# A change to a kernel

A Trainium2 kernel in raw Bass. Each change is traced through the code before it is run; then its result is given, and at the end why.

## The inputs

From the reference program:

~~~python
D_MODEL = 1024
BATCH = 1
SEQ = 1024
DEPTH = 1
CTX_LEN = 256
GRID_W = 64
EXPAND = 2
D_INNER = EXPAND * D_MODEL
D_FOURIER = D_INNER // 4
FOURIER_GROUP = 64
N_FOURIER_GROUPS = D_FOURIER // FOURIER_GROUP
D_SSD = D_INNER - D_FOURIER
SSD_HEAD_DIM = 64
N_SSD_HEADS = D_SSD // SSD_HEAD_DIM
N_BC_GROUPS = 4
HEADS_PER_GROUP = N_SSD_HEADS // N_BC_GROUPS
D_STATE = 128
CONV_K = 3
CONV_CH = D_SSD + 2 * N_BC_GROUPS * D_STATE
CHUNK = 128
D_PROJ = 2 * D_FOURIER + D_SSD + CONV_CH + 2 * N_SSD_HEADS
PROJ_SPLITS = (D_FOURIER, 2 * D_FOURIER, 2 * D_FOURIER + D_SSD, 2 * D_FOURIER + D_SSD + CONV_CH)
EPS = 1e-6
CHUNK_2 = 64
Q_BLOCK = 128
HEAD_DIM = 64
N_HEADS_FOX = 8
N_HEADS_DSA = 8
IDX_HEADS = 8
IDX_DIM = 64
TOPK_MAX = 256
ROPE_THETA = 10000.0
N_GROUPS = 4
EXPERTS_PER_GROUP = 8
N_EXPERTS = N_GROUPS * EXPERTS_PER_GROUP
TOP_K_INNER = 2
D_EXPERT = 512
W_FOX = N_HEADS_FOX * HEAD_DIM
W_DSA = N_HEADS_DSA * HEAD_DIM
_drawn_inputs = setup_inputs
def setup_inputs(seed=0):
    out = dict(first_inputs(seed))
    for name, value in second_inputs(seed + 1).items():
        if name != "x":
            out[name + "_2"] = value
    return out
def setup_inputs(seed=0):
    import zlib
    import numpy as np
    out = dict(_drawn_inputs(seed))
    spreads = {}
    factors = {'ctx': 8.0,
     'c_ctx': 8.0,
     'norm_w': 2.689,
     'conv_b': 5.427,
     'd_skip': 4.883,
     'ssd_norm_w': 3.558,
     'b_fourier': 8.0,
     'ada_b_2': 3.384,
     'norm1_g_2': 6.25,
     'norm2_g_2': 3.134,
     'b_gate_2': 8.0,
     'qn_fox_2': 8.0,
     'kn_fox_2': 8.0,
     'qn_dsa_2': 8.0,
     'kn_dsa_2': 8.0,
     'router_b_grp_2': 7.9,
     'router_b_exp_2': 8.0}
    for name, (base, spread) in spreads.items():
        noise = np.random.default_rng([zlib.crc32(name.encode()), seed]).standard_normal(out[name].shape)
        drawn = base * np.exp(spread * noise) if base else spread * noise
        out[name] = __import__('jax').numpy.asarray(drawn.astype(out[name].dtype))
    for name, factor in factors.items():
        out[name] = (out[name] * factor).astype(out[name].dtype)
    return out
~~~

## The kernel

This version passes the check below. Parts that the changes do not touch are left out, as marked.

~~~python
import numpy as np
import concourse.bass as bass
from concourse import mybir
from contextlib import ExitStack
F32, R32, I32 = mybir.dt.float32, mybir.dt.float32r, mybir.dt.int32
U32 = mybir.dt.uint32
ALU, ACT, AX = mybir.AluOpType, mybir.ActivationFunctionType, mybir.AxisListType
D, SEQ, CTX, P, KD = 1024, 1024, 256, 128, 8
NT, NC = SEQ // P, CTX // P
TOK = SEQ + CTX
DF, DS, NBC, NST = 512, 1536, 4, 128
NH, HP, HG = 24, 64, 6
# ... lines 13 to 16 left out
C_ID, C_LE, C_GE, C_GT, C_LT, C_ONE = range(6)
COLS2 = 4816
C_FQ, C_FK, C_FV, C_FL, C_DQ, C_DK, C_DV, C_IQ, C_IK, C_IW, C_GF = 0, 512, 1024, 1536, 1544, 2056, 2120, 2184, 2696, 2760, 2768
TOPK, NAH, HD = 256, 8, 64
DONE = -3e38
NE, NG, EG, DE = 32, 4, 8, 512
# ... lines 23 to 30 left out
        self.sem, self.unit, self.n = sem, unit, 0
    def up(self):
        self.n += 1
        return self.sem, self.unit
    def at(self, k):
        assert k > 0
        return self.sem, k * self.unit
    def now(self):
        return self.sem, self.n * self.unit
# ... lines 40 to 42 left out
        self.pe, self.dve, self.act, self.pool, self.sp = nc.tensor, nc.vector, nc.scalar, nc.gpsimd, nc.sync
        self.retired, self.clears = [], 0
        self.arrived, self.cleared = nc.alloc_semaphore("stage_left"), nc.alloc_semaphore("semaphores_cleared")
        self.bank = ctx.enter_context(nc.psum_tensor("banks", [P, 8, 512], F32))
# ... lines 47 to 56 left out
class Stage:
    def __init__(self, core, until=None):
        self.core, self.stack, self.signals = core, ExitStack(), []
        self.until = until or (core.pe, core.dve, core.act, core.pool, core.sp)
    def sb(self, name, shape, dt=F32, **where):
        return self.stack.enter_context(self.core.nc.sbuf_tensor(name, shape, dt, **where))
    def both(self, name, shape, **where):
# ... lines 64 to 66 left out
    def sem(self, name, unit=1):
        s = self.core.nc.alloc_semaphore(name)
        self.signals.append(Signal(s, unit))
        return self.signals[-1]
# ... lines 71 to 78 left out
        core = self.core
# ... lines 80 to 87 left out
def over(ap, axis, n):
    a = ap.unsqueeze(axis)
    shape = list(a.shape)
    shape[axis] = n
    return a.to_broadcast(shape)
# ... lines 93 to 98 left out
def products(pe, out, pairs, start=True, stop=True):
    for n, (a, b) in enumerate(pairs):
        last = pe.matmul(out, a, b, start=start and n == 0, stop=stop and n == len(pairs) - 1)
    return last
def three(ah, al, bh, bl):
    return [(ah, bh), (ah, bl), (al, bh)]
def turns(pe, pairs, ident):
    for o, a in pairs:
        last = pe.transpose(o, a, ident)
    return last
# ... lines 109 to 144 left out
        self.core, self.dram = core, dram
        self.raw = [s.sb(f"w_raw{b}", [P, KD, 256]) for b in range(3)]
        self.raw_in = [s.dma(f"w_raw_in{b}") for b in range(3)]
    def load(self, p, free=None):
        sp, g = self.core.sp, p - self.PIECES
# ... lines 150 to 159 left out
def front(core, dram, tables, cs, taps, ring, hh, hl, split_first):
    pe, dve, act, pool, sp = core.pe, core.dve, core.act, core.pool, core.sp
    mats, eps = tables["mats"], tables["eps"][:, 0:1]
    with Stage(core, (dve, act, pool, sp)) as s:
# ... lines 164 to 170 left out
        squared, rooted, inverted, normed, turned, copied = (s.sem("n_" + k) for k in ("squared", "rooted", "inverted", "normed", "turned", "copied"))
        summed, lined, cols_turned, flat_turned, cols_out, moded = (s.sem("n_" + k) for k in (
# ... lines 173 to 273 left out
        def lows(n):
            n0, m, _, k = parts[n]
# ... lines 276 to 295 left out
        self.core, self.ring = core, ring
        self.all = s.sb("w1", [P, 2, 2, KD, 256], R32)
        self.w = [[self.all[:, b, k] for k in range(2)] for b in range(2)]
        self.halves, self.parted, self.summed = s.sem("w1_high_done"), s.sem("w1_split"), s.sem("xbc_summed")
# ... lines 300 to 306 left out
def project_channels(core, dram, tables, taps, ring, splits, hh, hl, ready):
    pe, dve, act, pool, sp = core.pe, core.dve, core.act, core.pool, core.sp
    ident = tables["mats"][:, C_ID, :]
    w, parted, summed = splits.w, splits.parted, splits.summed
# ... lines 311 to 437 left out
def project_tokens(core, dram, tables, cs, ring, splits, hh, hl, banks_free):
    pe, dve, act, pool, sp = core.pe, core.dve, core.act, core.pool, core.sp
    win = dram["w_in"].rearrange("(k p) n -> p k n", p=P)
    with Stage(core) as s:
# ... lines 442 to 452 left out
        summed, gated, stored = s.sem("z_summed"), s.sem("z_silu_done"), [s.dma(f"z_stored{n}") for n in range(4)]
# ... lines 454 to 492 left out
        def fetch_mod(q):
            w_name, b_name, _, _, at = mods[q]
# ... lines 495 to 519 left out
        def close_mod(q):
            _, _, to, _, at = mods[q]
# ... lines 522 to 573 left out
class Transforms:
    def __init__(self, core, s, dram, tables, t, Xs, xds, H, HB):
        self.core, self.dram, self.tables, self.t, self.Xs, self.xds, self.H, self.HB = core, dram, tables, t, Xs, xds, H, HB
        half, n = SEQ // 2, NT + NC
        self.half = half
# ... lines 579 to 596 left out
        self.z_in, self.closed, self.biased, self.gated, self.stored = s.pair("f_z_in"), s.sem("f_closed"), s.sem("f_biased"), s.sem("f_gated"), s.pair("f_stored")
        self.bias, self.an = s.sb("s_bias", [P, 2 * NH]), s.sb("s_an", [P, 2 * NH])
        self.p, self.q, self.a = (s.sb("s_" + k, [P, n, 2 * NH]) for k in "pqa")
        self.rows_in, self.vec, self.sca, self.cum_summed = s.dma("s_rows_in"), s.sem("s_vec"), s.sem("s_sca"), s.sem("s_cum_summed")
        self.sums_copied, self.sums_stored, self.tables_done = s.sem("s_sums_copied"), s.dma("s_sums_stored"), s.sem("s_tables_done")
        self.back = s.sb("s_Hback", [P, DS])
# ... lines 603 to 608 left out
        sp, dram = self.core.sp, self.dram
# ... lines 610 to 619 left out
        sp, dram = self.core.sp, self.dram
# ... lines 621 to 624 left out
        dve, half, u, even = self.core.dve, self.half, self.u, self.even
# ... lines 626 to 631 left out
        pe, bank = self.core.pe, self.core.bank
# ... lines 633 to 638 left out
        act, dve, bank = self.core.act, self.core.dve, self.core.bank
# ... lines 640 to 642 left out
        pe, act, bank, half = self.core.pe, self.core.act, self.core.bank, self.half
# ... lines 644 to 649 left out
    def mix_tokens(self, j):
        pe, bank, half = self.core.pe, self.core.bank, self.half
# ... lines 652 to 658 left out
        for n in range(2):
            pairs = [(self.AC[:, k, 0, of], self.CS[:, 0, k, half * n:half + n]) for k in range(4)] + [(self.A_mid[:, of], self.edge[:, half * n:half + n])]
# ... lines 661 to 663 left out
        act, bank, b = self.core.act, self.core.bank, 1 + 2 * (j % 2)
# ... lines 665 to 671 left out
        dve, bank, half, A = self.core.dve, self.core.bank, self.half, self.A[j % 2]
# ... lines 673 to 681 left out
        sp = self.core.sp
# ... lines 683 to 687 left out
    def close(self, t):
        pe, bank = self.core.pe, self.core.bank
        if t == 0:
            pe.wait_ge(*self.w_in.at(2))
            pe.wait_ge(*self.out.at(8))
            pe.wait_ge(*self.edges_out.at(1))
        if t >= 4:
            pe.wait_ge(*self.biased.at(t - 3))
        products(pe, bank[:, 1 + t % 4, :], [(self.mT[:, k, P * t:P * t + P], self.wf[:, k, :]) for k in range(4)]).then_inc(*self.closed.up())
# ... lines 697 to 710 left out
        act, dve, vec, sca, p, q, n = self.core.act, self.core.dve, self.vec, self.sca, self.p, self.q, NT + NC
# ... lines 712 to 724 left out
        pe, act, dve, sp, vec, n, bank, mats, a = (self.core.pe, self.core.act, self.core.dve, self.core.sp, self.vec, NT + NC, self.core.bank,
                                                   self.tables["mats"], self.a)
# ... lines 727 to 747 left out
        act, dve, vec, sca, t, p, q, bank = self.core.act, self.core.dve, self.vec, self.sca, self.t, self.p, self.q, self.core.bank
        act.wait_ge(*self.cum_summed.at(1))
        dve.wait_ge(*self.cum_summed.at(1))
        for half in range(2):
# ... lines 752 to 765 left out
        dve.tensor_scalar(t["back"][:], p[:, 0:NT, NH:2 * NH], -1.0, None, ALU.mult).then_inc(*self.tables_done.up())
        dve.wait_ge(*vec.now())
    def load_X(self, k):
        sp, tile = self.core.sp, self.steps[k][0]
# ... lines 770 to 773 left out
        dve, (tile, way, _, _) = self.core.dve, self.steps[k]
# ... lines 775 to 832 left out
def state_space(core, dram, tables):
    pe, dve, act, pool, sp = core.pe, core.dve, core.act, core.pool, core.sp
    mats = tables["mats"]
    with Stage(core) as s:
# ... lines 837 to 851 left out
        M = [[s.sb(f"s_M{b}{w}", [P, HG, P]) for w in range(2)] for b in range(2)]
# ... lines 853 to 857 left out
        rows_in, xb_in, X_in, z_in, stored = s.dma("s_norm_rows_in"), s.pair("s_xb_in"), s.pair("s_X_in"), s.dma("s_z_in"), s.pair("s_mix_stored")
        sums_in = s.pair("s_sums_in")
        cb_summed, cb_done = s.sem("cb_summed"), s.sem("cb_done")
        diffed, E_done, M_done, timed_done, off_summed, scaled, summed, gathered = (s.sem("s_" + k) for k in (
            "diffed", "E_done", "M_done", "timed", "y_off_summed", "y_off_scaled", "y_summed", "y_gathered"))
        skipped, weighed, stepping, stepped = (s.sem("s_" + k) for k in ("skipped", "weighed", "H_summed", "H_stepped"))
        vec, z_used, squared, rooted, gated = (s.sem("s_" + k) for k in ("gate_vec", "z_used", "squared", "rooted", "gated"))
        MASK = (mats[:, C_LE, :], mats[:, C_GE, :])
        N = NBC * NT
# ... lines 867 to 962 left out
        def both(n):
# ... lines 964 to 1062 left out
    def __init__(self, core, s, name, vec, rooted, sq=None):
        self.core, self.vec, self.rooted = core, vec, rooted
# ... lines 1065 to 1067 left out
        dve, act, vec, rooted = self.core.dve, self.core.act, self.vec, self.rooted
# ... lines 1069 to 1076 left out
def close_first(core, dram, tables, hh, hl, hl_raw, rows, spare, look_ahead, ahead, second):
    pe, dve, act, pool, sp = core.pe, core.dve, core.act, core.pool, core.sp
    ident = tables["mats"][:, C_ID, :]
    eps = tables["eps"][:, 0:1]
    with Stage(core) as s:
# ... lines 1082 to 1090 left out
        quarter, gated, added, vec, rooted = (s.sem("c_" + k) for k in ("quarter_summed", "gated", "added", "vec", "rooted"))
# ... lines 1092 to 1153 left out
        def close(t):
            y = h = acc[t]
            dve.wait_ge(*added.at(NT + t + 1))
            norm.rstd(y, eps)
            dve.scalar_tensor_tensor(out=x1[:], in0=y, scalar=norm.rs[:, 0:1], in1=fin, op0=ALU.mult, op1=ALU.mult).then_inc(*x1_done.up())
            sp.wait_ge(*x1_done.at(t + 1))
            sp.dma_start(dram["x1"][P * t:P * t + P, :], x1[:]).then_inc(*x1_stored.up())
            dve.wait_ge(*x1_done.at(t + 1))
            norm.rstd(x1[:], eps)
            dve.scalar_tensor_tensor(out=h, in0=x1[:], scalar=norm.rs[:, 0:1], in1=gain, op0=ALU.mult, op1=ALU.mult).then_inc(*vec.up())
            dve.wait_ge(*vec.now())
            dve.tensor_tensor(h, h, shift, ALU.add).then_inc(*h_done.up())
# ... lines 1166 to 1232 left out
def angles(core, s, dram, tables, vec, gains):
    dve, act, pool, sp = core.dve, core.act, core.pool, core.sp
    inv, posi, pos = s.sb("h_inv", [P, 32]), s.sb("h_posi", [P, NT], I32), s.sb("h_pos", [P, NT])
    cos, sin, ang, red, kk = (s.sb("h_" + k, [P, NT, 32]) for k in ("cos", "sin", "ang", "red", "kk"))
    rows_in, angles_done, scaled = s.dma("h_rows_in"), s.sem("h_angles_done"), s.sem("h_gains_done")
    sp.dma_start(inv[:], row(dram["rope_inv"])).then_inc(*rows_in.up())
    with core.nc.allow_non_contiguous_dma(reason="one position a partition"):
# ... lines 1240 to 1265 left out
        for to, table, half in zip(own, (cos, sin, cos, sin), (0, 1, 1, 0)):
# ... lines 1267 to 1271 left out
class Selection:
    def __init__(self, core, s, rows):
        self.core = core
        flat, at, self.score = flat2(rows[:]), 0, {}
# ... lines 1276 to 1318 left out
    def mark(self, g, k, tiles):
        dve, pool, done, j = self.core.dve, self.core.pool, self.done, self.groups[g][k]
        L, t, sc, need = P * (j + 1), self.bits[g][:, k:k + 1].bitcast(F32), self.score[j], self.need[g][:, k:k + 1]
        e, before = (a[:, 0:L] for a in tiles[2 * (k % 2):2 * (k % 2) + 2])
# ... lines 1323 to 1345 left out
        self.core, self.hh, self.hl, self.raw, self.raw_in = core, hh, hl, raw, raw_in
# ... lines 1347 to 1349 left out
        self.high_done, self.low_done, self.summed = s.sem("p_w_high_done"), s.sem("p_w_low_done"), s.sem("p_summed")
# ... lines 1351 to 1356 left out
        return sum(n for _, n in self.chunks[i][1])
# ... lines 1358 to 1360 left out
        sp, n = self.core.sp, 2 * i + half
        if n >= 2:
            sp.wait_ge(*self.low_done.at(n - 1))
        to = 0
        for at, m in self.chunks[i][1]:
# ... lines 1366 to 1389 left out
        last = products(pe, self.core.bank[:, u % 4, 0:n], [p for k in ks for p in three(
            *(a[:, k, P * m:P * m + P] for a in (self.hh, self.hl)), *(a[:, k, 0:n] for a in self.w[i % 2]))], start=ks[0] == 0, stop=ks[-1] == KD - 1)
        if ks[-1] == KD - 1:
            last.then_inc(*self.summed.up())
def project_second(core, dram, tables, second, chosen, ahead):
    pe, dve, act, pool, sp = core.pe, core.dve, core.act, core.pool, core.sp
    ident, eps = tables["mats"][:, C_ID, :], tables["eps"][:, 0:1]
    with Stage(core) as s:
        o = [s.sb(f"p_o{b}", [P, 512]) for b in range(3)]
        chunks, units, width, summed, bank_read = second.chunks, second.units, second.width, second.summed, second.bank_read
# ... lines 1400 to 1402 left out
        kind = lambda u: chunks[units[u][0]][0]
# ... lines 1404 to 1419 left out
        def begin(u):
# ... lines 1421 to 1423 left out
            act.wait_ge(*summed.at(u + 1))
# ... lines 1425 to 1433 left out
            act.activation(o[b][:, 0:width(i)], src, ACT.Copy).then_inc(*evicted(act, u))
# ... lines 1435 to 1444 left out
            if k == "small":
                sp.dma_start(dram["proj"][at, C_DV:C_DV + HD], o[b][:, 72:136]).then_inc(*o_stored[b].up())
# ... lines 1447 to 1463 left out
        def normed(u):
            i, m = units[u]
            k, b = kind(u), u % 3
            if k in ("fq", "fk", "dq", "small"):
                nh = 1 if k == "small" else 8
                act.wait_ge(*vec.now())
                act.activation(sd[:, 0:nh], ss[:, 0:nh], ACT.Sqrt, bias=eps, scale=1.0 / 64).then_inc(*rooted.up())
                dve.wait_ge(*rooted.now())
                done(dve.reciprocal(rs[:, 0:nh], sd[:, 0:nh]))
                if k == "small":
                    done(dve.tensor_scalar(o[b][:, 8:72], o[b][:, 8:72], rs[:, 0:1], None, ALU.mult))
                else:
                    o_free(dve, u)
                    dve.tensor_tensor(h3(o[b][:]), h3(core.bank[:, u % 4, :]), over(rs[:], 2, 64), ALU.mult).then_inc(*evicted(dve, u))
            if k in ("dq", "iq", "small"):
                for e in (dve, pool):
                    e.wait_ge(*o_ready[u])
                    e.wait_ge(*vec.now())
                if k == "small":
                    rotate(o[b][:, 8:72], 1, m, factors["dgk"])
                    pool.wait_ge(*vec.now())
                    rotate(o[b][:, 136:200], 1, m, factors[None])
                else:
                    rotate(o[b][:], 8, m, factors["dgq" if k == "dq" else None])
                o_ready[u] = vec.now()
        def turn(u):
# ... lines 1490 to 1495 left out
            if k == "small":
                turns(pe, [(core.bank[0:64, 4 + z, 0:128], o[b][:, 8:72]), (core.bank[0:64, 4 + z, 128:256], o[b][:, 136:200])], ident).then_inc(*head_turned.up())
                src, (hi, lo) = core.bank[0:64, 4 + z, 0:256], (flat2(t)[0:64, 0:256] for t in part[z])
            else:
                turns(pe, [(core.bank[:, 4 + z, 128 * c:128 * c + 128], o[b][:, 128 * c:128 * c + 128]) for c in range(4)], ident).then_inc(*head_turned.up())
# ... lines 1501 to 1506 left out
            if gain:
                act.activation(hi, src, ACT.Copy, scale=gain[:, 0:1]).then_inc(*head_high.up())
                dve.wait_ge(*head_high.at(n + 1))
                dve.scalar_tensor_tensor(out=lo, in0=src, scalar=gain[:, 0:1], in1=hi.bitcast(F32), op0=ALU.mult, op1=ALU.subtract).then_inc(*head_low.up())
            else:
                act.activation(hi, src, ACT.Copy).then_inc(*head_high.up())
# ... lines 1513 to 1525 left out
        def gates():
# ... lines 1527 to 1546 left out
            pe.transpose(core.bank[0:64, 7, 0:128], flat(ft), ident).then_inc(*gates_summed.up())
            act.wait_ge(*gates_summed.at(2))
            act.activation(fx[0][:], core.bank[0:64, 7, 0:128], ACT.Copy).then_inc(*gates_high.up())
# ... lines 1550 to 1600 left out
        with Stage(core) as si:
            ikk, ikl = (si.sb(f"i_{k}", [2 * HD, SEQ], R32) for k in ("kk", "kl"))
            qt = [si.sb(f"i_q{b}", [2 * HD, NAH, P], R32) for b in range(2)]
# ... lines 1604 to 1606 left out
            scored, relu, vec = si.sem("i_scored"), si.sem("i_relu"), si.sem("i_vec")
# ... lines 1608 to 1613 left out
            def score(j0, h):
                for e in range(2):
                    j = j0 + e
                    L, wt, sc, n, banks = P * (j + 1), iw[:, j, h:h + 1], chosen.score[j], j - 2, flat2(core.bank[:, 4 + 2 * e:6 + 2 * e, :])
# ... lines 1618 to 1621 left out
                    for at in range(0, L, 512):
                        m = min(512, L - at)
                        last = products(pe, banks[:, at:at + m], [(qt[e][:, h, :], k[:, at:at + m]) for k in (ikk, ikl)])
                    last.then_inc(*scored.up())
                    if h == NAH - 1:
                        tile_used[n] = scored.now()
                        if n + 2 < NT - 2:
                            load_tile(n + 2)
                    act.wait_ge(*scored.now())
                    if r_free[e]:
                        act.wait_ge(*r_free[e])
                    act.activation(R[e][:, 0:L], banks[:, 0:L], ACT.Relu).then_inc(*relu.up())
                    bank_free[e] = relu.now()
                    dve.wait_ge(*relu.now())
                    if h == 0:
                        dve.tensor_scalar(sc, R[e][:, 0:L], wt, None, ALU.mult).then_inc(*vec.up())
                    else:
                        dve.wait_ge(*added[e])
                        dve.scalar_tensor_tensor(out=sc, in0=R[e][:, 0:L], scalar=wt, in1=sc, op0=ALU.mult, op1=ALU.add).then_inc(*vec.up())
                    added[e] = r_free[e] = vec.now()
                    if h == NAH - 1:
                        d = sc[:, L - P:L]
# ... lines 1644 to 1646 left out
            pool.memset(R[0][HD:2 * HD, :], 0.0).then_inc(*zeroed.up())
            dve.wait_ge(*zeroed.at(1))
            dve.tensor_scalar(ikl[HD:2 * HD, :], R[0][HD:2 * HD, :], 0.0, None, ALU.add).then_inc(*vec.up())
# ... lines 1650 to 1652 left out
            for rows in (slice(0, HD), slice(HD, 2 * HD)):
                pool.dma_start(ikk[rows, :], dram["ikT"][0]).then_inc(*keys_in.up())
            pool.dma_start(ikl[0:HD, :], dram["ikT"][1]).then_inc(*keys_in.up())
# ... lines 1656 to 1658 left out
            for u in range(GATES, len(units)):
# ... lines 1660 to 1671 left out
                if (i, m) == (len(chunks) - 1, 0):
                    for e in (dve, pool):
                        e.wait_ge(*summed.at(second.before(i)))
# ... lines 1675 to 1678 left out
def second_input(core, dram, tables, rows, chosen, ahead):
    with Stage(core) as s:
        hh = s.sb("p_high", [P, KD, SEQ], R32)
        hl_raw, hl = s.both("p_low", [P, KD, SEQ])
# ... lines 1683 to 1688 left out
        close_first(core, dram, tables, hh, hl, hl_raw, rows, raw, look_ahead, ahead, second)
        core.wait_for_cleared()
        project_second(core, dram, tables, second, chosen, ahead)
def attentions(core, dram, tables, ahead):
    with Stage(core) as s:
        rows = s.sb("c_rows", [P, 5, D])
        chosen = Selection(core, s, rows)
# ... lines 1696 to 1698 left out
        second_input(core, dram, tables, rows, chosen, ahead)
        ahead.make_more_room()
        attend(core, dram, tables, chosen, ahead)
class Ahead:
    def __init__(self, core, s, dram):
        self.core, self.s, self.dram = core, s, dram
# ... lines 1705 to 1708 left out
    def make_room(self):
        self.raw, self.low = self.s.both("m_w_low", [P, 2 * KD, D], side="right")
    def make_more_room(self):
        self.bias = self.s.sb("m_bg", [P, 2 * D], side="right")
        self.gates = self.s.sb("m_gs0", [P, 2 * D], side="right")
        self.o_raw, self.o_low = self.s.both("m_oT_low0", [P, KD, P], side="right")
# ... lines 1715 to 1727 left out
        half = self.low[:, KD * b:KD * b + KD, :].rearrange("p k n -> p (k n)")
        return [half[:, 2 * SEQ * n:2 * SEQ * n + 2 * SEQ].rearrange("p (e n) -> p e n", e=2) for n in range(4)]
    def empty_fox(self, b):
        dve, nothing = self.core.dve, self.core.zero[HD:2 * HD, :].unsqueeze(2).to_broadcast([HD, 2, SEQ])
        _, _, fkl, fq1 = self.fox_buffers(b)
        for to in (fkl, fq1):
            dve.tensor_scalar(to[HD:2 * HD, :, :], nothing, 0.0, None, ALU.add).then_inc(*self.fox_emptied.up())
        dve.wait_ge(*self.fox_emptied.now())
        dve.tensor_scalar(fq1[HD:HD + 2, :, :], nothing[0:2, :, :], 1.0, None, ALU.add).then_inc(*self.fox_emptied.up())
        self.emptied.append(self.fox_emptied.now())
    def load_fox(self, c):
        pool, dram, b, two = self.core.pool, self.dram, c % 2, slice(2 * c, 2 * c + 2)
        fkk, fq, fkl, fq1 = self.fox_buffers(b)
        for rows in (slice(0, HD), slice(HD, 2 * HD)):
            pool.dma_start(fkk[rows, :, :], dram["fkT"][two].rearrange("h d n -> d h n")).then_inc(*self.fox_in[b].up())
        pool.dma_start(fq, dram["fqT"][two].rearrange("h d n -> d h n")).then_inc(*self.fox_in[b].up())
        pool.dma_start(fkl[0:HD, :, :], dram["fkl"][two, 0:HD, :].rearrange("h d n -> d h n")).then_inc(*self.fox_in[b].up())
        pool.dma_start(fq1[0:HD, :, :], dram["fqT"][two, 0:HD, :].rearrange("h d n -> d h n")).then_inc(*self.fox_in[b].up())
        if c < 2:
            pool.wait_ge(*self.emptied[b])
        pool.dma_start(fkl[HD:HD + 2, :, :], dram["fkl"][two, HD:HD + 2, :].rearrange("h d n -> d h n")).then_inc(*self.fox_in[b].up())
    def load(self, j):
        of = self.dram[("w_proj_fox_2", "w_proj_dsa_2", "w_out_2", "w_out_2")[j // 2]].rearrange("(k p) n -> p k n", p=P)
        k = 2 * (j if j >= 4 else j % 2) - (8 if j >= 4 else 0)
        self.core.pool.dma_start(self.raw[:, 2 * j:2 * j + 2, :], of[:, k:k + 2, :]).then_inc(*self.w_in[j].up())
def attend(core, dram, tables, chosen, ahead):
    pe, dve, act, pool, sp = core.pe, core.dve, core.act, core.pool, core.sp
    ident = tables["mats"][:, C_ID, :]
    with Stage(core) as s:
# ... lines 1757 to 1772 stand in the diff
            ins.then_inc(*vec.up())
            dve.wait_ge(*vec.now())
        halves = [slice(HD * half, HD * half + HD) for half in range(2)]
        pv = dram["proj"].rearrange("(t p) n -> p t n", p=P)
        nothing = core.zero[HD:2 * HD, :].unsqueeze(2).to_broadcast([HD, 2, SEQ])
        dve.memset(far[:, :, 0:SEQ - P], 0.0).then_inc(*vec.up())
        dve.wait_ge(*chosen.masks_in.at(1))
        done(dve.tensor_copy(far[:, :, SEQ - P:SEQ], diagonals))
        tile_used = {}
        def load_tile(n):
            if n >= 2:
                pool.wait_ge(*tile_used[n - 2])
            pool.dma_start(qt[n % 2][:], dram["dqT"][:, :, P * n:P * n + P].rearrange("h d n -> d h n")).then_inc(*q_in[n % 2].up())
        bank_free = [None, None]
        logits = lambda e, L: flat2(core.bank[:, 2 * e:2 * e + 2, :])[:, 0:L]
        def dots(e, L, operands):
            if bank_free[e]:
                pe.wait_ge(*bank_free[e])
            for at in range(0, L, 512):
                m = min(512, L - at)
# ... lines 1793 to 1799 stand in the diff
            for e in range(2):
                if kind == "fox":
                    if j == NT - 1:
                        pe.wait_ge(*fox_in[b].at(6 * (c // 2 + 1)))
                        if c < 2:
                            pe.wait_ge(*ahead.emptied[b])
                    at = slice(P * j, P * j + P)
                    dots(e, L, [(fq[b][:, e, at], fkk[b][:, e, :]), (fq1[b][:, e, at], fkl[b][:, e, :])])
                else:
                    if c == 0:
# ... lines 1810 to 1813 left out
                    dots(e, L, [(qt[j % 2][:, h, :], dkk), (qt[j % 2][:, h, :], dkl)])
                score_ready[i, e] = scored.now()
            if kind == "fox" and j == 0:
                pool.wait_ge(*scored.now())
# ... lines 1818 to 1822 left out
            if kind == "dsa" and c == 3:
                tile_used[j] = scored.now()
                if j + 2 < NT:
                    load_tile(j + 2)
        def maxima(i):
            kind, j, c = pairs[i]
            L, b = P * (j + 1), i % 3
            if kind == "fox" or j < TOPK // P:
                mask = far[:, 0 if kind == "fox" else 1, SEQ - L:SEQ]
# ... lines 1832 to 1835 left out
            if i >= 3:
                dve.wait_ge(*turn_done[i - 3])
            for e in range(2):
                dve.wait_ge(*score_ready[i, e])
                dve.tensor_tensor_reduce(out=prob[b][:, e, 0:L], in0=logits(e, L), in1=mask, scale=-1.0, scalar=3.4e38, op0=ALU.add,
                                         op1=ALU.min, accum_out=nm[b][:, e:e + 1]).then_inc(*vec.up())
                max_done[i, e] = bank_free[e] = vec.now()
        def exponentials(i):
            _, j, _ = pairs[i]
            L, b = P * (j + 1), i % 3
            for e in range(2):
                act.wait_ge(*max_done[i, e])
                act.activation(prob[b][:, e, 0:L], prob[b][:, e, 0:L], ACT.Exp, bias=nm[b][:, e:e + 1], scale=-1.0,
                               accum_out=sm[b][:, e:e + 1]).then_inc(*exped.up())
            exp_done[i] = exped.now()
# ... lines 1851 to 1870 stand in the diff
                    pe.wait_ge(*turns_free[q % 2])
                turns(pe, [(core.bank[:, 4 + q % 2, 256 * (k % 2) + 128 * e:256 * (k % 2) + 128 * e + 128], prob[b][:, e, P * k:P * k + P])
                           for k in blocks for e in range(2)], ident).then_inc(*turned.up())
                act.wait_ge(*turned.now())
                if q == 0 and i >= 2:
                    act.wait_ge(*sum_done[i - 2])
                m = len(blocks)
                act.activation(PT[i % 2][:, 2 * q:2 * q + m, :, :].rearrange("p k e n -> p (k e n)"), core.bank[:, 4 + q % 2, 0:256 * m], ACT.Copy).then_inc(*copied.up())
                turns_free[q % 2] = copied.now()
            turn_done[i], copy_done[i] = turned.now(), copied.now()
# ... lines 1881 to 1908 stand in the diff
                ahead.load_outputs()
        sp.dma_start(fv[:], pv[:, :, C_FV:C_FV + 512]).then_inc(*values_in[0].up())
        def load_rest():
            ahead.empty_fox(1)
            dve.tensor_scalar(dkl[HD:2 * HD, :], nothing[:, 0, :], 0.0, None, ALU.add).then_inc(*vec.up())
            ahead.load_fox(1), load_tile(0), load_tile(1)
            for rows in halves:
# ... lines 1916 to 1940 stand in the diff
            chosen.fill(2 if pairs[i][0] == "fox" else 0 if pairs[i][1] < TOPK // P else 1, R)
def merge(core, dram, tables, look_ahead, ahead):
    pe, dve, act, pool, sp = core.pe, core.dve, core.act, core.pool, core.sp
    ident, eps = tables["mats"][:, C_ID, :], tables["eps"][:, 0:1]
    with Stage(core) as s:
        wph, woh = (s.sb(f"m_{k}_high", [P, KD, D], R32) for k in ("wp", "wo"))
        (wp_raw, wpl), (wo_raw, wol) = ((ahead.raw[:, at, :], ahead.low[:, at, :]) for at in (slice(0, KD), slice(KD, 2 * KD)))
        wr = s.sb("m_wr", [P, KD, NG + NE])
        gate, gain, shift = (s.sb("m_" + k, [P, D]) for k in ("gate", "gain", "shift"))
        bg = ahead.bias
        x, h = s.sb("m_x", [P, D]), s.sb("m_h", [P, D])
        oh, (o_raw, ol) = s.sb("m_oT_high", [P, KD, P], R32), zip((ahead.o_raw, ahead.o_low), s.both("m_oT_low1", [P, KD, P]))
# ... lines 1953 to 1957 left out
        vec, rooted, biased, gates_done = (s.sem("m_" + k) for k in ("vec", "rooted", "biased", "gates_done"))
# ... lines 1959 to 1961 left out
        projected, gated, merged, closed, scaled, x2_done, h_done, routed, logits_done = (s.sem(f"m_{k}") for k in (
            "projected", "gated", "merged", "closed", "scaled", "x2_done", "h_done", "routed", "logits_done"))
# ... lines 1964 to 1967 left out
        def split_weights(n):
            hi, lo, raw = (a[:, n % KD, :] for a in ((wph, wpl, wp_raw) if n < KD else (woh, wol, wo_raw)))
            act.wait_ge(*w_in[n // 2].at(1))
            act.activation(hi, raw, ACT.Copy).then_inc(*w_high.up())
# ... lines 1972 to 1983 left out
        def turn(q, src, turned):
            if bank_free:
                pe.wait_ge(*bank_free[-1])
            turns(pe, [(turn_bank(q)[:, P * j:P * j + P], src[:, 512 * q + P * j:512 * q + P * j + P]) for j in range(4)], ident).then_inc(*turned.up())
# ... lines 1988 to 1995 left out
        def split_o(t):
            b = t % 2
            act.wait_ge(*(o_in[b].at(2 * ((t + 1) // 2)) if t else ahead.o_in.at(2)))
            for j in range(2):
# ... lines 2000 to 2002 left out
                act.activation(hi, raw, ACT.Copy).then_inc(*o_high.up())
# ... lines 2004 to 2022 left out
        def project(t):
            b = t % 2
            for j in range(2):
# ... lines 2026 to 2030 left out
                for k in range(4 * j, 4 * j + 4):
                    if t == 0:
                        pe.wait_ge(*w_split.at(k + 1))
                    for half in range(2):
                        last = products(pe, core.bank[:, 2 * j + half, :], three(oh[:, k, :], ol[b][:, k, :], *(a[:, k, 512 * half:512 * half + 512] for a in (wph, wpl))),
# ... lines 2036 to 2043 left out
        def turn_merged(t):
            if t:
                act.wait_ge(*closed.at(t))
            pe.wait_ge(*merged.at(t + 1))
            for q in range(2):
                src = turn(q, gs[t % 2], m_turned)
                hi, lo = (a[:, 4 * q:4 * q + 4, :] for a in (mh, ml))
                act.activation(hi, src, ACT.Copy).then_inc(*m_high.up())
# ... lines 2052 to 2054 left out
        def close(t):
            if t:
                pe.wait_ge(*scaled.at(t))
            for k in range(KD):
                if k % 4 == 0:
                    pe.wait_ge(*m_low.at(2 * t + k // 4 + 1))
                if t == 0:
                    pe.wait_ge(*w_split.at(KD + k + 1))
                for half in range(2):
                    last = products(pe, core.bank[:, 4 + half, :], three(mh[:, k, :], ml[:, k, :], *(a[:, k, 512 * half:512 * half + 512] for a in (woh, wol))),
                                    start=k == 0, stop=k == KD - 1)
            last.then_inc(*closed.up())
        def finish(t):
# ... lines 2068 to 2070 left out
            dve.wait_ge(*closed.at(t + 1))
# ... lines 2072 to 2074 left out
            dve.tensor_tensor(h[:], flat(2), gate[:], ALU.mult).then_inc(*scaled.up())
            dve.wait_ge(*scaled.at(t + 1))
# ... lines 2077 to 2087 left out
        def turn_normed(t):
# ... lines 2089 to 2091 left out
            for q in range(2):
                src = turn(q, h, h_turned)
                act.activation(hT[:, 4 * q:4 * q + 4, :], src, ACT.Copy).then_inc(*h_copied.up())
            bank_free.append(h_copied.now())
        def router(t):
# ... lines 2097 to 2102 left out
            products(pe, core.bank[:, 0, 0:NG + NE], [(hT[:, k, :], wr[:, k, :]) for k in range(KD)]).then_inc(*routed.up())
# ... lines 2104 to 2137 left out
def route(core, dram, tables, rows, look_ahead, here, slot_there, weighed):
    pe, dve, act, pool, sp = core.pe, core.dve, core.act, core.pool, core.sp
    with Stage(core) as s:
        new = lambda name, *shape: s.sb("r_" + name, [P, *shape])
        vec, exped, counted = s.sem("r_vec"), s.sem("r_exped"), s.sem("r_counted")
# ... lines 2143 to 2176 left out
        act.activation(gl[:], gl[:], ACT.Exp).then_inc(*exped.up())
# ... lines 2178 to 2196 left out
        products(pe, runs, [(mats[:, C_ONE, :], w32[:, t, :]) for t in range(NT)]).then_inc(*counted.up())
        done(dve.tensor_tensor(t2[:], m[1][:], m[0][:], ALU.subtract))
        act.wait_ge(*vec.now())
        act.activation(t2[:], t2[:], ACT.Exp).then_inc(*exped.up())
        dve.wait_ge(*exped.at(1))
# ... lines 2202 to 2225 left out
        for j in range(2):
            some = slice(NT * j, NT * j + NT)
            done(dve.tensor_tensor(there[:, some, :], over(tile_numbers[:], 1, NT), over(tile_of[:, j, :], 2, SLOT_TILES), ALU.is_equal))
            dve.tensor_tensor(tokens_there[:, some, :], there[:, some, :], over(token_no[:], 2, SLOT_TILES), ALU.mult).then_inc(*placed.up())
            dve.tensor_tensor(here[:, some, :], over(spread[:], 1, NT), over(row_of[:, j, :], 2, P), ALU.is_equal).then_inc(*placed.up())
# ... lines 2231 to 2245 left out
        dve.wait_ge(*exped.at(2))
# ... lines 2247 to 2254 left out
        products(pe, core.bank[:, 7, 0:SLOT_TILES], [(here[:, n, :], slot_there[:, n, :]) for n in range(2 * NT)]).then_inc(*weighed.up())
class Weights:
    def __init__(self, core, s, dram):
        self.core, self.s, self.dram = core, s, dram
        self.order = [(0, 0), (0, 1)] + [piece for m in range(1, FIXED) for piece in ((m, 0), (m, 1), (m - 1, 2))] + [(FIXED - 1, 2)]
        self.order += [(m, j) for m in range(FIXED, SLOT_TILES) for j in range(3)]
        self.at = {piece: n for n, piece in enumerate(self.order)}
        self.raw, self.raw_in, self.high, self.low = [], [s.dma(f"e_raw_in{b}") for b in range(RAWS)], [], []
        self.high_done, self.low_done = s.sem("e_high_done"), s.sem("e_low_done")
        self.summed = [s.sem(f"e_w{k}_summed") for k in (1, 3, 2)]
# ... lines 2265 to 2273 left out
        sp, p = self.core.sp, self.at[m, j]
# ... lines 2275 to 2278 left out
        to = self.raw[p % RAWS][:].rearrange("p (k n) -> p k n", k=DE // P if j == 2 else KD)
        sp.dma_start(to, of).then_inc(*self.raw_in[p % RAWS].up())
    def split_high(self, m, j):
# ... lines 2282 to 2285 left out
        act.activation(self.high[p % HIGHS][:], self.raw[p % RAWS][:], ACT.Copy).then_inc(*self.high_done.up())
# ... lines 2287 to 2294 left out
def experts(core, dram, tables, weights, y, g, gate_row, weighed):
    pe, dve, act, pool, sp = core.pe, core.dve, core.act, core.pool, core.sp
    ident = tables["mats"][:, C_ID, :]
    with Stage(core) as s:
# ... lines 2299 to 2331 left out
        def up(m, j):
            pe.wait_ge(*weights.low_done.at(weights.at[m, j] + 1))
            pe.wait_ge(*x_low.at(2 * m + 2))
            if m:
                pe.wait_ge(*(acted, gated)[j].at(m))
            wh, wl = weights.parts(m, j)
            pairs = [pair for k in range(KD) for pair in three(xh[:, k, :], xl[:, k, :], wh[:, k, :], wl[:, k, :])]
            last = products(pe, core.bank[:, j, :], pairs)
            last.then_inc(*(first, third)[j].up())
# ... lines 2341 to 2362 left out
        def down(m):
# ... lines 2364 to 2369 left out
            for half in range(2):
                cols = slice(512 * half, 512 * half + 512)
                pairs = [pair for k in range(DE // P) for pair in three(gh[:, k, :], gl[:, k, :], wh[:, k, cols], wl[:, k, cols])]
# ... lines 2373 to 2558 left out
~~~

## The check

Each version is built for the chip and then run in the instruction-level simulator with its race detector on. The run must end, and the outputs must be finite and agree with the reference within bounds. A version can fail by a data race, a semaphore race, a deadlock, NaN or inf, wrong values, a read of memory that it has not written, or a refusal by the build. The simulator fills memory that was never written with NaN and refuses most reads of bytes that still belong to an earlier tile.

## Change 1, to the kernel above

~~~diff
--- before.py
+++ after.py
@@ -1757,16 +1757,16 @@
         far, diagonals = ahead.bias[:].rearrange("p (m n) -> p m n", m=2), flat2(tables["dt"][:])[:, 0:2 * P].rearrange("p (m n) -> p m n", m=2)
         fkk, fq, fkl, fq1 = zip(ahead.fox_buffers(0), ahead.fox_buffers(1))
         dkk, dkl = (s.sb(f"a_{k}", [2 * HD, SEQ], R32) for k in ("dkk", "dkl"))
-        fv, dv = s.sb("a_fv", [P, NT, 512]), s.sb("a_dv", [P, NT, 2, HD])
+        fv, dv = s.sb("a_fv", [P, NT, 512]), s.sb("a_dv", [P, NT, HD])
         qt = [s.sb(f"a_q{b}", [2 * HD, NAH, P], R32) for b in range(2)]
         prob = [s.sb(f"a_P{b}", [P, 2, SEQ]) for b in range(3)]
         PT = [s.sb(f"a_PT{b}", [P, NT, 2, P]) for b in range(2)]
         R = [s.sb(f"a_R{b}", [P, SEQ]) for b in range(4)]
         nm, sm, rc = ([s.sb(f"a_{k}{b}", [P, 2]) for b in range(3)] for k in ("nm", "sm", "rc"))
-        o = [s.sb(f"a_o{b}", [P, 2, P]) for b in range(2)]
+        o, rows = ([s.sb(f"a_{k}{b}", [P, P]) for b in range(2)] for k in ("o", "inverse"))
         vec, values_in, keys_in = s.sem("a_vec"), s.pair("a_values_in"), s.dma("a_keys_in")
         fox_in, q_in = ahead.fox_in, s.pair("a_q_in")
-        scored, exped, scaled = (s.sem("a_" + k) for k in ("scored", "exped", "scaled"))
+        scored, exped, inverse_turned, inverse_copied = (s.sem("a_" + k) for k in ("scored", "exped", "inverse_turned", "inverse_copied"))
         turned, copied, summed, closed, stored = *(s.sem("a_" + k) for k in ("turned", "copied", "summed", "closed")), s.pair("a_stored")
         core.clear_retired()
         def done(ins):
@@ -1793,7 +1793,7 @@
                 last = products(pe, core.bank[:, 2 * e + at // 512, 0:m], [(q, k[:, at:at + m]) for q, k in operands])
             last.then_inc(*scored.up())
         pairs = [("fox", j, c) for c in range(4) for j in reversed(range(NT))] + [("dsa", j, c) for j in range(NT) for c in range(4)]
-        score_ready, exp_done, inverse_done, scale_done, turn_done, copy_done, sum_done, out_free, max_done = ({} for _ in range(9))
+        score_ready, exp_done, inverse_done, turn_done, copy_done, sum_done, out_free, max_done = ({} for _ in range(8))
         def scores(i):
             kind, j, c = pairs[i]
             L, b = P * (j + 1), c % 2
@@ -1851,20 +1851,15 @@
         def inverses(i):
             b = i % 3
             dve.wait_ge(*exp_done[i])
+            if i >= 3:
+                dve.wait_ge(*inverse_turned.at(i - 2))
             dve.reciprocal(rc[b][:], sm[b][:]).then_inc(*vec.up())
             inverse_done[i] = vec.now()
-        def normed(i):
-            _, j, _ = pairs[i]
-            L, b = P * (j + 1), i % 3
-            pool.wait_ge(*inverse_done[i])
-            both = prob[b][:, :, 0:L]
-            pool.tensor_tensor(both, both, over(rc[b][:], 2, L), ALU.mult).then_inc(*scaled.up())
-            scale_done[i] = scaled.now()
         turns_free = [None, None]
         def turn_probs(i):
             _, j, _ = pairs[i]
             b = i % 3
-            pe.wait_ge(*scale_done[i])
+            pe.wait_ge(*exp_done[i])
             for q in range(j // 2 + 1):
                 blocks = range(2 * q, min(2 * q + 2, j + 1))
                 if turns_free[q % 2]:
@@ -1881,28 +1876,35 @@
         def weigh_values(i):
             kind, j, c = pairs[i]
             z = i % 2
-            out = core.bank[:, 6 + z, 0:256]
             pe.wait_ge(*copy_done[i])
             if i == 0:
                 pe.wait_ge(*values_in[0].at(1))
             if pairs[i] == ("dsa", 0, 0):
-                pe.wait_ge(*values_in[1].at(2))
+                pe.wait_ge(*values_in[1].at(1))
             if i >= 2:
                 pe.wait_ge(*out_free[i - 2])
-            products(pe, out, [(fv[:, k, P * c:P * c + P] if kind == "fox" else dv[:, k, :, :].rearrange("p a d -> p (a d)"),
-                                PT[z][:, k, :, :].rearrange("p e n -> p (e n)")) for k in range(j + 1)]).then_inc(*summed.up())
+            pe.wait_ge(*inverse_done[i])
+            pe.transpose(core.bank[:, 6 + z, P:2 * P], over(rc[i % 3][:], 2, HD), ident).then_inc(*inverse_turned.up())
+            act.wait_ge(*inverse_turned.now())
+            act.activation(rows[z][:], core.bank[:, 6 + z, P:2 * P], ACT.Copy).then_inc(*inverse_copied.up())
+            for k in range(j + 1):
+                for e in range(2):
+                    at = P * c + HD * e
+                    last = pe.matmul(core.bank[HD * e:HD * e + HD, 6 + z, 0:P], fv[:, k, at:at + HD] if kind == "fox" else dv[:, k, :], PT[z][:, k, e, :],
+                                     start=k == 0, stop=k == j)
+            last.then_inc(*summed.up())
             sum_done[i] = summed.now()
         def close(i):
             kind, j, c = pairs[i]
             z, at = i % 2, slice(P * j, P * j + P)
-            act.wait_ge(*sum_done[i])
+            dve.wait_ge(*sum_done[i])
+            dve.wait_ge(*inverse_copied.at(i + 1))
             if i >= 2:
-                act.wait_ge(*stored[z].at(2 * (i // 2)))
-            act.activation(o[z][:].rearrange("p e n -> p (e n)"), core.bank[:, 6 + z, 0:256], ACT.Copy).then_inc(*closed.up())
+                dve.wait_ge(*stored[z].at(i // 2))
+            dve.tensor_tensor(o[z][:], core.bank[:, 6 + z, 0:P], rows[z][:], ALU.mult).then_inc(*closed.up())
             out_free[i] = closed.now()
             sp.wait_ge(*closed.now())
-            for e in range(2):
-                sp.dma_start(dram[f"o{kind}T"][P * c + HD * e:P * c + HD * e + HD, at], o[z][HD * e:HD * e + HD, e, :]).then_inc(*stored[z].up())
+            sp.dma_start(dram[f"o{kind}T"][P * c:P * c + P, at], o[z][:]).then_inc(*stored[z].up())
             if pairs[i] == ("dsa", TOPK // P - 1, 3):
                 sp.wait_ge(*max_done[i, 1])
                 ahead.load_bias()
@@ -1916,25 +1918,24 @@
                 pool.dma_start(dkk[rows, :], dram["dkT"][0]).then_inc(*keys_in.up())
             pool.dma_start(dkl[0:HD, :], dram["dkT"][1]).then_inc(*keys_in.up())
             return vec.now()
-        for half in range(2):
-            sp.dma_start(dv[:, :, half, :], pv[:, :, C_DV:C_DV + HD]).then_inc(*values_in[1].up())
+        sp.dma_start(dv[:], pv[:, :, C_DV:C_DV + HD]).then_inc(*values_in[1].up())
         ahead.load_gates()
         N = len(pairs)
-        for p in range(-2, N + 1):
+        for p in range(-2, N + 2):
             if p == 1:
                 all_emptied = load_rest()
             if p + 2 < N:
                 scores(p + 2)
             if 0 <= p < N:
                 turn_probs(p)
-            if 0 <= p - 1:
+            if 0 <= p - 1 < N:
                 weigh_values(p - 1)
+            if 0 <= p - 2:
+                close(p - 2)
             if 0 <= p + 1 < N:
-                inverses(p + 1), normed(p + 1)
+                inverses(p + 1)
             if p + 2 < N:
                 maxima(p + 2), exponentials(p + 2)
-            if 0 <= p - 1:
-                close(p - 1)
             if p + 2 == N:
                 ahead.add_bias()
             i = min(p + 2, N - 1)
~~~

### Trace

1. Hunks in order.
 - Allocation: `dv` becomes `[P, NT, HD]`; `o` becomes two `[P, P]`; new `rows` is two `[P, P]`; `scaled` goes; `inverse_turned` and `inverse_copied` arrive.
 - Dictionaries: `scale_done` removed, 8 names for 8 dicts.
 - `inverses`: new wait `inverse_turned.at(i - 2)`; Pool's `normed` is gone; `turn_probs` waits on `exp_done[i]`.
 - `weigh_values`: transpose of broadcast `rc` into bank 6+z, columns 128:256; ACT copies it to `rows[z]`; matmuls write columns 0:128 in two partition halves.
 - `close`: DVE multiplies into `o[z]`; one store of 128 rows.
 - Loop: one `dv` load, range to N+2, `close(p - 2)` before `inverses(p + 1)`.

2. Space and names. `o` took 2 x 1024 bytes per partition; `o` and `rows` now take 4 x 512 = 2048. `dv` falls from 4096 to 2048. There is no growth. `for rows in halves` sits inside `load_rest`, so that `rows` is local there and does not rebind the list read by `weigh_values`.

3. Does the broadcast transpose give the right factor? `over(rc[i % 3][:], 2, HD)` is `[P, 2, 64]`, so output row 64e + d holds 1/sum of head e for the 128 queries. The output of the values matmul has row 64e + d and query columns. The layouts agree. The innermost step of 0 is in a free dimension; dim 0 still steps partitions. Operand is fp32, output fp32 in PSUM, 128 columns. Nothing printed refuses it.

4. Values matmuls. For e = 0 the output is partitions 0:64, for e = 1 it is 64:128, columns 0:128 of bank 6+z. The stationary operand is `fv[:, k, at:at + HD]` with at = 128c + 64e, or `dv[:, k, :]`; both have 64 columns, matching the output's 64 partitions. Could `start` of e = 1 clear the bits of e = 0? The Trainium skill's PSUM page gives the zero region as bank times the written quadrants: 0 and 1 for one group, 2 and 3 for the other. They are disjoint. `start` clears bits, not data, so columns 128:256 keep their contents. The values are not the problem here.

5. Slot reuse of `rc` and `sm`. For i = 3, `inverses(3)` writes `rc[0]` after `inverse_turned.at(1)`, which is the transpose of pair 0. It is issued at p = 2; `weigh_values(0)` was issued at p = 1. For i = 63 the wait is 61, the transpose of pair 60, slot 0; 63 % 3 = 0. `sm[b]` is rewritten by `exponentials(i + 3)` after `max_done[i + 3, e]`, a `vec` value later than the reciprocal's increment on DVE. That reuse is ordered.

6. `prob` without Pool. `exp_done[i]` covers both heads, since it is taken after the loop over e. PE then transposes, and `maxima(i + 3)` waits `turn_done[i]` before rewriting the slot. Dropping the normalisation changes only where the scale is applied. The waits removed with `normed` protected Pool's own read of `rc` and write of `prob`, which no longer exist.

7. `rows[z]` and `o[z]`. `weigh_values(i)` makes PE wait `out_free[i - 2]`, the DVE multiply of pair i - 2; then the transpose, then ACT's write after `inverse_turned`. So the read of `rows[z]` for i - 2 is finished. `close(i)` waits `inverse_copied.at(i + 1)` and `stored[z].at(i // 2)`: for i = 2, one store on z = 0; for i = 63, 31 stores on z = 1 from pairs 1, 3, ..., 61. The counts match one store per pair. `values_in[1].at(1)` matches the single load.

8. Loop progress. At p = 1, `weigh_values(0)` waits `inverse_done[0]`, issued at p = -1. At p = 2, `close(0)` waits `sum_done[0]` from p = 1. At p = 64, `weigh_values(63)` and `close(62)`; at p = 65, `close(63)` alone. ACT's queue in a trip is turn copies of p, inverse copy of p - 1, exponentials of p + 2; none waits for something behind it. No cycle appears.

9. Bank 6+z inside one `weigh_values`. The lines are
 `pe.transpose(core.bank[:, 6 + z, P:2 * P], ...).then_inc(*inverse_turned.up())`,
 `act.wait_ge(*inverse_turned.now())`,
 `act.activation(rows[z][:], core.bank[:, 6 + z, P:2 * P], ACT.Copy).then_inc(*inverse_copied.up())`,
 then `pe.matmul(core.bank[HD * e:HD * e + HD, 6 + z, 0:P], ...)`.
 Is there a PE wait between the transpose and the first matmul? PE's waits (`copy_done[i]`, `values_in`, `out_free[i - 2]`, `inverse_done[i]`) all stand before the transpose. The only wait on `inverse_copied` in the loop over the pairs is DVE's, in `close`. So the matmuls and ACT's read of the same bank are both free as soon as the transpose ends.

10. Do the byte ranges save it? ACT reads columns 128:256 on partitions 0 to 127; PE writes columns 0:128 on the same partitions. The bytes are disjoint, but the bank and all four quadrants are shared. The PSUM page of the Trainium skill says that a TensorE write against a ScalarE read in one bank times quadrant collides even at disjoint columns, with wrong read data, and that a guard must go by bank times quadrant.

11. How near are they in time, by hand? Pair 0 is fox, j = 7: 16 matmuls follow the transpose at once, while ACT starts its copy on the semaphore. For j = 0 there are two matmuls. In the long case the overlap covers the whole copy. ACT may also be delayed by earlier turn copies, but no wait in PE's stream holds the matmuls until the read is done. For i = 1 the same occurs in bank 7. The previous version had ACT read this bank only after `sum_done[i]`, and PE write only after `out_free[i - 2]`, so this pairing is new.

12. DVE's later read of bank 6+z comes after `sum_done[i]` and `inverse_copied`, and the next PE write waits `out_free`. That access is ordered.

13. Weighing. Arithmetic, slots, counts and progress close. The one open access is ACT's copy of the turned inverses against PE's value matmuls in the same bank, met at the first pair and on every pair after it, with no semaphore between them. The forecast is a PSUM bank conflict reported as a data race; the remaining doubt is whether the detector goes by bank or by disjoint bytes.

Verdict before the run: it fails with a data race (chance of passing: 14 in 100).

### Result

The version was refused by the build.

~~~text
AssertionError: matmul: the stationary operand (lhsT) lowers to [[2, 128], [1, 2], [0, 64]], which must be a [K, M] pattern with exactly one free dimension (got 3 dims including the partition dim); slice or rearrange lhsT so its free dims merge (the compiler back end: "RHS AP can only have one free dimension")
  line 2522, in second_block: attentions(core, dram, tables, ahead)
  line 1701, in attentions: attend(core, dram, tables, chosen, ahead)
  line 1932, in attend: weigh_values(p - 1)
  line 1887, in weigh_values: pe.transpose(core.bank[:, 6 + z, P:2 * P], over(rc[i % 3][:], 2, HD), ident).then_inc(*inverse_turned.up())
~~~

## Trying a fix

The message refuses the `pe.transpose` in `weigh_values`: its stationary operand lowers to [[2, 128], [1, 2], [0, 64]], that is 128 partitions and then two free dimensions, where one is allowed. `over(rc[i % 3][:], 2, HD)` views a two-column tile, and steps of 1 and 0 cannot merge; the change's transpose line set it off, and step 3 wrongly let it through. A repair must supply 128 contiguous columns. Writing them from `reciprocal` needs no further instruction, and keeps the slot wait in `inverses`. No other printed transpose takes such an operand. Behind the refusal stands the fault of steps 9 to 11: PE may write columns 0:128 while ACT reads 128:256 of the same bank. PE must wait for `inverse_copied` between transpose and products.

~~~diff
--- before.py
+++ after.py
@@ -1763,5 +1763,6 @@
         PT = [s.sb(f"a_PT{b}", [P, NT, 2, P]) for b in range(2)]
         R = [s.sb(f"a_R{b}", [P, SEQ]) for b in range(4)]
-        nm, sm, rc = ([s.sb(f"a_{k}{b}", [P, 2]) for b in range(3)] for k in ("nm", "sm", "rc"))
+        nm, sm = ([s.sb(f"a_{k}{b}", [P, 2]) for b in range(3)] for k in ("nm", "sm"))
+        rc = [s.sb(f"a_rc{b}", [P, P]) for b in range(3)]
         o, rows = ([s.sb(f"a_{k}{b}", [P, P]) for b in range(2)] for k in ("o", "inverse"))
         vec, values_in, keys_in = s.sem("a_vec"), s.pair("a_values_in"), s.dma("a_keys_in")
@@ -1854,5 +1855,5 @@
             if i >= 3:
                 dve.wait_ge(*inverse_turned.at(i - 2))
-            dve.reciprocal(rc[b][:], sm[b][:]).then_inc(*vec.up())
+            dve.reciprocal(rc[b][:].rearrange("p (e d) -> p e d", e=2), over(sm[b][:], 2, HD)).then_inc(*vec.up())
             inverse_done[i] = vec.now()
         turns_free = [None, None]
@@ -1885,7 +1886,8 @@
                 pe.wait_ge(*out_free[i - 2])
             pe.wait_ge(*inverse_done[i])
-            pe.transpose(core.bank[:, 6 + z, P:2 * P], over(rc[i % 3][:], 2, HD), ident).then_inc(*inverse_turned.up())
+            pe.transpose(core.bank[:, 6 + z, P:2 * P], rc[i % 3][:], ident).then_inc(*inverse_turned.up())
             act.wait_ge(*inverse_turned.now())
             act.activation(rows[z][:], core.bank[:, 6 + z, P:2 * P], ACT.Copy).then_inc(*inverse_copied.up())
+            pe.wait_ge(*inverse_copied.now())
             for k in range(j + 1):
                 for e in range(2):
~~~

The operand is now one run of 128 columns, and the new wait separates ACT's read from PE's products. The three `rc` tiles take 1536 bytes per partition against the 2048 that `dv` gave up. PE waits for ACT, whose earlier copies need only earlier PE work, so no cycle appears. What remains is whether `reciprocal` takes a broadcast input, and what `chosen.fill`, whose body is left out, does on the added last trip. Chance of passing: 80 in 100.

The patched version passed the check.

The run confirms that the build takes the flat operand and `reciprocal`'s broadcast input; it was simulated, not run on a chip. The patch cures the fault for the check. The PE wait was never tested alone, so no run proves that the check needs it. `act.wait_ge(*sum_done[i])` before that copy, recorded after the products, would also order the pair, with ACT waiting for the products in place of PE for the copy. Two sentences above need correcting. The repair did not have to supply 128 contiguous columns: the message asks only for a pattern with exactly one free dimension. And ACT's queue ahead of the inverse copy holds not only copies but also exponentials, which wait for DVE through `max_done`; the passing run ended, which bears out that no cycle appears.

## Why change 1 failed

The rule comes from the message: `transpose` passes its data as the stationary operand of a matmul, and all its free dimensions must merge into one. Two adjacent ones with counts above 1 merge only if the outer step equals inner step times inner count, here 0. Before the change the inverses' broadcast was read only by `pool.tensor_tensor`, and the stationary `dv` view had real, contiguous columns.

On a chip. The build refuses this version, so no program exists and nothing reaches a chip.

The trace in hindsight. Step 3 went wrong: "The innermost step of 0 is in a free dimension; dim 0 still steps partitions. ... Nothing printed refuses it." It checked layout, dtype and the partition step, but assumed that a stationary operand may keep two free dimensions. The removed line flattened that operand with `dv[:, k, :, :].rearrange("p a d -> p (a d)")`, a hint that its shape matters. Writing out the step and count pairs would have shown a pattern that cannot merge.

Step 13 called ACT's copy against the value matmuls "the one open access", which is false because the transpose's operand was open too, and it forecast a simulator finding without settling whether the build gave a program.

The conflict in steps 9 to 11 was not run. By the PSUM page of the Trainium skill it remains a sound finding about the code: in the failing version no wait separates the ScalarE read from the value matmuls in bank 6+z. The patched version adds `pe.wait_ge(*inverse_copied.now())` there, so its pass does not show what the detector would have said without that wait.

To carry over. When a broadcast or multi-axis view becomes the data of a PE transpose or another stationary operand, write its lowered step and count pairs and check that all free dimensions merge into one. A step of 0 under a non-zero outer step with count above 1 does not merge.
